# A change to a kernel

A Trainium2 kernel in Tile. Each change is traced through the code before it is run; then its result is given, and at the end why.

## The inputs

From the reference program:

~~~python
D_MODEL = 2048
BATCH = 1
SEQ = 256
DEPTH = 2
GRID_W = 64
MLA_HEADS = 8
Q_LORA = 512
KV_LORA = 512
QK_NOPE = 128
QK_ROPE = 64
V_HEAD = 128
ROPE_THETA = 10000.0
Q_BLOCK = 128
NA_HEADS = 8
NA_HEAD_DIM = 128
NA_KH = 8
NA_KW = 16
D_FF = 4 * D_MODEL
EPS = 1e-6
MLA_W = MLA_HEADS * V_HEAD
NA_W = NA_HEADS * NA_HEAD_DIM
IN_WIDTHS = (Q_LORA, KV_LORA, QK_ROPE, NA_W, NA_W, NA_W, D_MODEL, D_MODEL)
IN_SPLITS = tuple(int(v) for v in np.cumsum(IN_WIDTHS)[:-1])
IN_TOTAL = int(sum(IN_WIDTHS))
kernel_name = "hybrid_mla_natten_sqrelu_encoder"
_drawn_inputs = setup_inputs
def setup_inputs(seed: int = 0) -> dict:
    key = jax.random.key(seed)
    ks = jax.random.split(key, 16)
    f32 = jnp.float32
    def w(k, shape, fan_in):
        return jax.random.normal(k, shape, f32) * fan_in ** -0.5
    def gain(k, shape):
        return 1.0 + 0.01 * jax.random.normal(k, shape, f32)
    return {
        "x": jax.random.normal(ks[0], (BATCH, SEQ, D_MODEL), f32),
        "norm_mix": gain(ks[1], (DEPTH, D_MODEL)),
        "w_in": w(ks[2], (DEPTH, D_MODEL, IN_TOTAL), D_MODEL),
        "norm_qa": gain(ks[3], (DEPTH, Q_LORA)),
        "w_uq": w(ks[4], (DEPTH, Q_LORA, MLA_HEADS * (QK_NOPE + QK_ROPE)), Q_LORA),
        "norm_kva": gain(ks[5], (DEPTH, KV_LORA)),
        "w_ukv": w(ks[6], (DEPTH, KV_LORA, MLA_HEADS * (QK_NOPE + V_HEAD)), KV_LORA),
        "rpb": 0.02 * jax.random.normal(ks[7], (DEPTH, NA_HEADS, 2 * NA_KH - 1, 2 * NA_KW - 1), f32),
        "w_o_mla": w(ks[8], (DEPTH, MLA_W, D_MODEL), MLA_W),
        "w_o_na": w(ks[9], (DEPTH, NA_W, D_MODEL), NA_W),
        "w_out": w(ks[10], (DEPTH, D_MODEL, D_MODEL), D_MODEL),
        "norm_mlp": gain(ks[11], (DEPTH, D_MODEL)),
        "w_ff1": w(ks[12], (DEPTH, D_MODEL, D_FF), D_MODEL),
        "w_ff2": w(ks[13], (DEPTH, D_FF, D_MODEL), D_FF),
        "norm_final": gain(ks[14], (D_MODEL,)),
    }
def setup_inputs(seed=0):
    import zlib
    import numpy as np
    out = dict(_drawn_inputs(seed))
    spreads = {}
    factors = {'norm_mix': 8.0,
     'norm_qa': 8.0,
     'norm_kva': 8.0,
     'rpb': 8.0,
     'norm_mlp': 4.886,
     'norm_final': 5.589}
    for name, (base, spread) in spreads.items():
        noise = np.random.default_rng([zlib.crc32(name.encode()), seed]).standard_normal(out[name].shape)
        drawn = base * np.exp(spread * noise) if base else spread * noise
        out[name] = __import__('jax').numpy.asarray(drawn.astype(out[name].dtype))
    for name, factor in factors.items():
        out[name] = (out[name] * factor).astype(out[name].dtype)
    return out
~~~

## The kernel

This version passes the check below.

~~~python
from contextlib import ExitStack
import concourse.bass as bass
import concourse.tile as tile
from concourse import mybir
from concourse.masks import make_identity
from concourse._compat import with_exitstack
F32 = mybir.dt.float32
F32R = mybir.dt.float32r
AF = mybir.ActivationFunctionType
ALU = mybir.AluOpType
AX = mybir.AxisListType
P = 128
S = 256
D = 2048
DEPTH = 2
LORA = 512
HEADS = 8
NOPE, ROPE, VD = 128, 64, 128
GRID_W = 64
NA_KH, NA_KW = 8, 16
EPS = 1e-6
NEG = -1.0e30
RPB_W = 2 * NA_KW - 1
NC = D // P
C_Q, C_KV, C_KPE, C_QN, C_KN, C_VN, C_GA, C_GB = 0, 512, 1024, 1088, 2112, 3136, 4160, 6208
MLA_SCALE = float((NOPE + ROPE) ** -0.5)
NA_SCALE = float(128 ** -0.5)
G_MIX, G_MLP, G_QA, G_KVA, G_ALL = 0, 2 * NC, 4 * NC, 4 * NC + 8, 4 * NC + 16
NSLOT, SMALL, RBUFS, HBUFS = 52, 8, 3, 4
FIRST, SECOND = (3, 5), (2, 4, 6)
MIXED, MERGED = (1, 2, 3), (1, 2, 3)
ORDER = [0, 4, 1, 5, 2, 6, 3, 7]
SPACING, LAG1, LAG2 = 6, 13, 3
@with_exitstack
def trunk(ctx: ExitStack, tc: tile.TileContext, x, w_in, w_uq, w_ukv, rpb, w_o_mla, w_o_na,
          w_out, w_ff1, w_ff2, gains, gain_fin, cos, sin, turns, halves, mask, out):
    nc = tc.nc
    const = ctx.enter_context(tc.tile_pool(name="const", bufs=1))
    slots = ctx.enter_context(tc.tile_pool(name="slots", bufs=NSLOT))
    keep = ctx.enter_context(tc.tile_pool(name="keep", bufs=2))
    raws = ctx.enter_context(tc.tile_pool(name="raws", bufs=RBUFS))
    psum = ctx.enter_context(tc.tile_pool(name="psum", bufs=8, space=bass.MemoryType.PSUM))
    tmp = wpool = spool = None
    hbufs, smalls, strips = HBUFS, SMALL, False
    def bank():
        return psum.tile([P, 512], F32, tag="bank", name="bank", bufs=8)
    abank = bank
    def pair():
        return slots.tile([P, 512], F32R, tag="slot", name="pair")
    def wide():
        return slots.tile([P, 512], F32, tag="slot", name="wide")
    def small():
        return tmp.tile([P, S], F32, tag="small", name="small", bufs=smalls)
    keep.tile([P, 48], F32, name="phase", bufs=1)
    ident = const.tile([P, P], F32, name="ident")
    make_identity(nc, ident)
    ones = const.tile([P, P], F32, name="ones")
    nc.gpsimd.memset(ones, 1.0)
    mhalf = const.tile([P, 2], F32, name="mhalf")
    nc.gpsimd.memset(mhalf, -0.5)
    g_sb = const.tile([P, G_ALL], F32, name="g_sb")
    nc.scalar.dma_start(g_sb, gains)
    cos_sb = const.tile([P, S], F32, name="cos_sb")
    sin_sb = const.tile([P, S], F32, name="sin_sb")
    turn = const.tile([P, P], F32, name="turn")
    half = const.tile([P, 2], F32, name="half")
    mask_sb = const.tile([P, GRID_W], F32, name="mask_sb")
    def tables():
        for sb, src in ((mask_sb, mask), (cos_sb, cos), (sin_sb, sin), (turn, turns), (half, halves)):
            nc.sync.dma_start(sb, src)
    xt = [const.tile([P, D], F32, name=f"xt{t}") for t in range(2)]
    pending, queued, clock = [], [], [0, -100]
    def tick():
        clock[0] += 1
        for i, (ready, gen) in enumerate(pending):
            if ready <= clock[0]:
                advance(i)
                return
        if queued and clock[0] - clock[1] >= SPACING:
            clock[1] = clock[0]
            pending.append((clock[0], queued.pop(0)))
            advance(len(pending) - 1)
    def advance(i):
        gen = pending[i][1]
        lag = next(gen, None)
        if lag is None:
            pending.pop(i)
        else:
            pending[i] = (clock[0] + lag, gen)
    def drain():
        while pending or queued:
            if pending:
                clock[0] = max(clock[0], pending[0][0])
            tick()
    def start(gen, lag):
        pending.append((clock[0] + lag, gen))
    def have(acts, k):
        while acts[k] is None:
            advance(min(range(len(pending)), key=lambda i: pending[i][0]))
        return acts[k]
    def split(dst, src, scale=1.0):
        nc.scalar.activation(dst[:, :S], src, AF.Copy, scale=scale)
        if isinstance(scale, float) and scale == 1.0:
            nc.vector.tensor_tensor(dst[:, S:], src, dst[:, :S].bitcast(F32), op=ALU.subtract)
        else:
            nc.vector.scalar_tensor_tensor(dst[:, S:], src, scale, dst[:, :S].bitcast(F32),
                                           op0=ALU.mult, op1=ALU.subtract)
    def parts(src):
        hi, lo = (wpool.tile([P, 2048 if strips else 1024], F32R, tag=tag, name=tag,
                             bufs=3 if strips else hbufs)[:, :src.shape[-1]] for tag in ("hi", "lo"))
        nc.scalar.copy(hi, src)
        nc.vector.tensor_tensor(lo, src, hi.bitcast(F32), op=ALU.subtract)
        return hi, lo
    def weights(w, nk, c0, n, before=None):
        step = 2 if before else 4
        for k0 in range(0, nk, 2):
            if before:
                before(k0)
            if k0 % step == 0:
                raw = raws.tile([P, 2048], F32, tag="raw", name="raw", bufs=RBUFS)
                raw = raw[:, :step * n].rearrange("p (k n) -> p k n", n=n)
                nc.sync.dma_start(raw, w[k0 * P:(k0 + step) * P, c0:c0 + n].rearrange("(k p) n -> p k n", p=P))
                if strips:
                    his, los = (t.rearrange("p (k n) -> p k n", n=n) for t in parts(raw.rearrange("p k n -> p (k n)")))
            if strips:
                yield k0, his[:, k0 % 4:k0 % 4 + 2], los[:, k0 % 4:k0 % 4 + 2]
                continue
            hi = wpool.tile([P, 1024], F32R, tag="hi", name="hi", bufs=hbufs)
            lo = wpool.tile([P, 1024], F32R, tag="lo", name="lo", bufs=hbufs)
            hi, lo = (t[:, :2 * n].rearrange("p (k n) -> p k n", n=n) for t in (hi, lo))
            src = raw[:, k0 % step:k0 % step + 2]
            nc.scalar.copy(hi, src)
            nc.vector.tensor_tensor(lo, src, hi.bitcast(F32), op=ALU.subtract)
            yield k0, hi, lo
    def weights_twice(w, nk, c0, n):
        raw = raws.tile([P, 2048], F32, tag="raw", name="raw", bufs=RBUFS)
        raw = raw[:, :nk * n].rearrange("p (k n) -> p k n", n=n)
        nc.sync.dma_start(raw, w[:nk * P, c0:c0 + n].rearrange("(k p) n -> p k n", p=P))
        for k0 in range(0, nk, 8):
            hi = wpool.tile([P, 1024], F32R, tag="hi", name="hi", bufs=hbufs)
            lo = wpool.tile([P, 1024], F32R, tag="lo", name="lo", bufs=hbufs)
            hi, lo = (t.rearrange("p (k e n) -> p k e n", e=2, n=n) for t in (hi, lo))
            src = raw[:, k0:k0 + 8]
            for e in range(2):
                nc.scalar.copy(hi[:, :, e], src)
                nc.vector.tensor_tensor(lo[:, :, e], src, hi[:, :, e].bitcast(F32), op=ALU.subtract)
            hi, lo = (t.rearrange("p k e n -> p k (e n)") for t in (hi, lo))
            yield k0, hi, lo
    def mm_b(ps, wh, wl, a, first, last):
        nc.tensor.matmul(ps, wh, a, start=first, stop=False)
        nc.tensor.matmul(ps[:, :S], wl, a[:, :S], start=False, stop=last)
    def sides(a, t):
        if isinstance(a, list):
            return a[0][t], a[1][t]
        return a[:, t * P:(t + 1) * P], a[:, S + t * P:S + (t + 1) * P]
    def mm_a(ps, a, t, wh, wl, first, last):
        ah, al = sides(a, t)
        nc.tensor.matmul(ps, ah, wh, start=first, stop=False)
        nc.tensor.matmul(ps, ah, wl, start=False, stop=False)
        nc.tensor.matmul(ps, al, wh, start=False, stop=last)
    def group_a(ps, acts, k0, nk, wh, wl):
        for t in range(2):
            for k in range(2):
                for i, a in enumerate(sides(have(acts, k0 + k), t)):
                    nc.tensor.matmul(ps[t], a, wh[:, k], start=k0 + k + i == 0, stop=False)
            tick()
        for t in range(2):
            for k in range(2):
                nc.tensor.matmul(ps[t], sides(have(acts, k0 + k), t)[0], wl[:, k], start=False, stop=k0 + k == nk - 1)
        tick()
    def mm_3(ps, ah, al, bh, bl, first, last):
        nc.tensor.matmul(ps, ah, bh, start=first, stop=False)
        nc.tensor.matmul(ps, ah, bl, start=False, stop=False)
        nc.tensor.matmul(ps, al, bh, start=False, stop=last)
    def whole(ps):
        h = small()
        nc.scalar.copy(h, ps[:, S:])
        t = small()
        nc.vector.tensor_tensor(t, ps[:, :S], h, op=ALU.add)
        return t
    def gemm_a(w, c0, acts, evac):
        nk = len(acts)
        ps = [bank() for _ in range(2)]
        for k0, wh, wl in weights(w, nk, c0, 512):
            group_a(ps, acts, k0, nk, wh, wl)
        for t in range(2):
            evac(t, ps[t])
    def gemm_b(w, c0, acts, evac, before=None, ahead=None):
        nk = len(acts)
        ps = [bank() for _ in range(4)]
        for k0, wh, wl in weights(w, nk, c0, 512, before):
            for m in range(4):
                for k in range(2):
                    nc.tensor.matmul(ps[m], wh[:, k, m * P:(m + 1) * P], have(acts, k0 + k), start=k0 + k == 0, stop=False)
                tick()
            for m in range(4):
                for k in range(2):
                    nc.tensor.matmul(ps[m][:, :S], wl[:, k, m * P:(m + 1) * P], have(acts, k0 + k)[:, :S],
                                     start=False, stop=k0 + k == nk - 1)
        if ahead:
            ahead()
        for m in range(4):
            evac(m, ps[m])
    def rows_of(col):
        dg = [keep.tile([P, P], F32, tag="diag", name="diag", bufs=4) for _ in range(2)]
        for t in range(2):
            nc.vector.tensor_scalar_mul(dg[t], ident, col[:, t:t + 1])
        yield 8
        pb = abank()
        for t in range(2):
            nc.tensor.matmul(pb[:, t * P:(t + 1) * P], ones, dg[t], start=True, stop=True)
        row = keep.tile([P, S], F32, tag="rrow", name="rrow", bufs=4)
        nc.vector.tensor_copy(row, pb[:, :S])
        return row
    def root(v, width, name):
        nc.vector.tensor_scalar(v, v, 1.0 / width, EPS, op0=ALU.mult, op1=ALU.add)
        col = keep.tile([P, 2], F32, tag="rcol", name=name, bufs=6)
        nc.gpsimd.tensor_tensor(col, v, mhalf, op=ALU.pow)
        return col
    class Norm:
        def __init__(self, width):
            self.width, self.acc = width, None
        def add(self, t):
            if self.acc is None:
                self.acc = tmp.tile([P, S], F32, tag="acc", name="acc", bufs=2)
                nc.scalar.activation(self.acc, t, AF.Square)
                return
            sq = small()
            nc.scalar.activation(sq, t, AF.Square)
            nc.vector.tensor_tensor(self.acc, self.acc, sq, op=ALU.add)
        def scales(self):
            ps = abank()
            for t in range(2):
                nc.tensor.matmul(ps[:, 2 * t:2 * t + 2], self.acc[:, t * P:(t + 1) * P], ones[:, :2],
                                 start=True, stop=True)
            v = keep.tile([P, 2], F32, tag="var", name="var", bufs=2)
            nc.vector.tensor_copy(v, ps[:, 0:4:2])
            self.col = root(v, self.width, "col")
            self.row = yield from rows_of(self.col)
    class RowNorm:
        def __init__(self):
            self.sums = keep.tile([P, 2, 4], F32, tag="sums", name="sums", bufs=2)
        def add(self, t, c4):
            junk = keep.tile([P, 512], mybir.dt.bfloat16, tag="junk", name="junk", bufs=1)
            nc.scalar.activation(junk, xt[t][:, c4 * 512:(c4 + 1) * 512], AF.Square,
                                 accum_out=self.sums[:, t, c4:c4 + 1])
        def scale(self):
            v = keep.tile([P, 2], F32, tag="var", name="var", bufs=2)
            nc.vector.tensor_reduce(v, self.sums, axis=AX.X, op=ALU.add)
            self.col = root(v, D, "col")
        def scales(self):
            self.scale()
            self.half = keep.tile([P, 2], F32, tag="rcol", name="half", bufs=6)
            nc.vector.tensor_scalar_mul(self.half, self.col, 0.5)
            self.row = yield from rows_of(self.col)
    def sums_of(f):
        s = wide()
        a11, a21, a12, a22 = (f[:, i * P:(i + 1) * P] for i in range(4))
        s1, s2, s3, s4 = (s[:, i * P:(i + 1) * P] for i in range(4))
        nc.vector.tensor_tensor(s1, a21, a22, op=ALU.add)
        nc.vector.tensor_tensor(s2, s1, a11, op=ALU.subtract)
        nc.vector.tensor_tensor(s4, a12, s2, op=ALU.subtract)
        nc.vector.tensor_tensor(s3, a21, a11, op=ALU.subtract)
        return s
    def forms(blocks, pairs, sums):
        for j in pairs:
            s = sums_of(blocks[j])
            h, lw = pair(), pair()
            nc.scalar.copy(h, s)
            nc.vector.tensor_tensor(lw, s, h.bitcast(F32), op=ALU.subtract)
            sums[j] = h, lw
            yield 6
    def blocks(acts, sums, pairs):
        def get(j):
            a = [have(acts, 2 * j + i) for i in range(2)]
            hi, lo = ([x[:, o + t * P:o + (t + 1) * P] for x in a for t in range(2)] for o in (0, S))
            if j in pairs:
                for v, x in zip((hi, lo), have(sums, j)):
                    v += [x[:, i * P:(i + 1) * P] for i in range(4)]
            return hi, lo
        return get
    def turned_pair(src, c, dst, j, strassen, take):
        tp = abank()
        for i in range(2):
            for t in range(2):
                nc.tensor.transpose(tp[:, (2 * i + t) * P:(2 * i + t + 1) * P],
                                    src(t)[:, (2 * c + i) * P:(2 * c + i + 1) * P], ident)
        f = [wide()]
        take(f[0], tp)
        if strassen:
            f.append(sums_of(f[0]))
        hi, lo = [], []
        for src in f:
            h, lw = pair(), pair()
            nc.scalar.copy(h, src)
            nc.vector.tensor_tensor(lw, src, h.bitcast(F32), op=ALU.subtract)
            hi += [h[:, i * P:(i + 1) * P] for i in range(4)]
            lo += [lw[:, i * P:(i + 1) * P] for i in range(4)]
        dst[j] = hi, lo
        return
        yield
    def gemm_s(w, c0, get, order, pairs, evac):
        b, count, total = {}, {}, {i: 0 for i in range(1, 9)}
        for j in order:
            for i in (range(1, 8) if j in pairs else (2, 3, 4, 8)):
                total[i] += 3 if j in pairs else 6
        def mm(i, x, y):
            if i not in b:
                b[i], count[i] = bank(), 0
            count[i] += 1
            nc.tensor.matmul(b[i], x, y, start=count[i] == 1, stop=count[i] == total[i])
        def products(*todo):
            for n, (i, ah, al, wh, wl) in enumerate(todo):
                mm(i, ah, wh)
                mm(i, al, wh)
                if n % 2:
                    tick()
            for i, ah, al, wh, wl in todo:
                mm(i, ah, wl)
        def cut(src):
            out, step = [], 2048 if strips else 1024
            for c in range(0, src.shape[-1], step):
                hi, lo = parts(src[:, c:min(c + step, src.shape[-1])])
                out += [(hi[:, i:i + 512], lo[:, i:i + 512]) for i in range(0, hi.shape[-1], 512)]
            return out
        first = next(j for j in order if j in pairs)
        for j in order:
            raw = raws.tile([P, 2048], F32, tag="raw", name="raw", bufs=RBUFS)
            nc.sync.dma_start(raw.rearrange("p (k n) -> p k n", n=1024),
                              w[2 * j * P:(2 * j + 2) * P, c0:c0 + 1024].rearrange("(k p) n -> p k n", p=P))
            if j not in pairs:
                ws = cut(raw)
                ah, al = get(j)
                products(*((i, ah[2 * k + t], al[2 * k + t], *ws[2 * k + side])
                           for k in range(2) for i, t, side in ((2, 0, 1), (3, 0, 0), (4, 1, 1), (8, 1, 0))))
                continue
            if j == first:
                drain()
            if strips:
                whole_ts = spool.tile([P, 2048], F32, tag="sums", name="sums", bufs=1)
                ts = whole_ts[:, :1024], whole_ts[:, 1024:]
            else:
                ts = [tmp.tile([P, 1024], F32, tag="pp", name="sums", bufs=2) for _ in range(2)]
            t1, t3, t2, t4 = (s[:, i:i + 512] for s in ts for i in range(0, 1024, 512))
            nc.vector.tensor_tensor(ts[0].rearrange("p (a n) -> p a n", a=2),
                                    raw[:, :512].rearrange("p (a n) -> p a n", a=1).to_broadcast([P, 2, 512]),
                                    raw[:, 512:1536].rearrange("p (a n) -> p a n", a=2), op=ALU.subtract)
            nc.vector.tensor_tensor(t2, raw[:, 1024:1536], t1, op=ALU.subtract)
            nc.vector.tensor_tensor(t4, raw[:, 1536:], t2, op=ALU.subtract)
            w11, w22, w21 = cut(raw[:, 512:])
            w1, w3, w2, w4 = cut(whole_ts) if strips else cut(ts[0]) + cut(ts[1])
            (a11, _, a12, a22, s1, s2, s3, s4), (l11, _, l12, l22, r1, r2, r3, r4) = get(j)
            products((1, a11, l11, *w11), (2, a12, l12, *w21), (3, s4, r4, *w22), (5, s1, r1, *w1),
                     (7, s3, r3, *w3), (6, s2, r2, *w2), (4, a22, l22, *w4))
        r11, r22, r12, r21 = (wide() for _ in range(4))
        add = lambda o, a, c: nc.vector.tensor_tensor(o, a, c, op=ALU.add)
        nc.scalar.copy(r11, b[1])
        add(r22, r11, b[6])
        add(r12, r22, b[5])
        add(r21, r22, b[7])
        add(r22, r21, b[5])
        add(r12, r12, b[3])
        add(r11, r11, b[2])
        add(r22, r22, b[8])
        add(r21, r21, b[4])
        evac({(0, 1): r11, (0, 0): r12, (1, 1): r21, (1, 0): r22})
    def turned(src, c4, dst, scale, sums, pairs):
        for c in range(0, 4, 2):
            tp = abank()
            for i in range(2):
                for t in range(2):
                    nc.tensor.transpose(tp[:, (2 * i + t) * P:(2 * i + t + 1) * P],
                                        src(t)[:, (c + i) * P:(c + i + 1) * P], ident)
            j = 2 * c4 + c // 2
            if j in pairs:
                f = wide()
                for i in range(2):
                    nc.scalar.activation(f[:, i * S:(i + 1) * S], tp[:, i * S:(i + 1) * S], AF.Copy,
                                         scale=scale(2 * j + i))
            for i in range(2):
                a = pair()
                if j in pairs:
                    split(a, f[:, i * S:(i + 1) * S])
                else:
                    split(a, tp[:, i * S:(i + 1) * S], scale(2 * j + i))
                dst[2 * j + i] = a
            if j in pairs:
                sums[j] = f
            yield 1
    def turned_x(c4, dst, g0, sums):
        return turned(lambda t: xt[t][:, c4 * 512:(c4 + 1) * 512], c4, dst,
                      lambda c: g_sb[:, g0 + c:g0 + c + 1], sums, MIXED)
    def normed(norm, src, g):
        a = pair()
        split(a, src, g_sb[:, g:g + 1])
        norm.add(src)
        return a
    def rope(t, put):
        pr = abank()[:, :S]
        nc.tensor.matmul(pr, turn, t, start=True, stop=True)
        u = small()
        nc.vector.tensor_tensor(u, pr, sin_sb, op=ALU.mult)
        nc.vector.tensor_tensor(t, t, cos_sb, op=ALU.mult)
        nc.vector.tensor_tensor(t, t, u, op=ALU.add)
        put(t)
        return
        yield
    def softmax_pv(s, scale, vt, j, put):
        nmx = tmp.tile([P, 2], F32, tag="nmx", name="nmx", bufs=4)
        nc.vector.tensor_reduce(nmx, s, axis=AX.X, op=ALU.max, negate=True)
        if scale != 1.0:
            nms = tmp.tile([P, 2], F32, tag="nmx", name="nms", bufs=4)
            nc.vector.tensor_scalar_mul(nms, nmx, scale)
            nmx = nms
        p = tmp.tile([P, 2, S], F32, tag="sp", name="p", bufs=3)
        sm = tmp.tile([P, 2], F32, tag="sm", name="sm", bufs=4)
        for b in range(2):
            nc.scalar.activation(p[:, b], s[:, b], AF.Exp, bias=nmx[:, b:b + 1], scale=scale,
                                 accum_out=sm[:, b:b + 1])
        inv = tmp.tile([P, 2], F32, tag="inv", name="inv", bufs=4)
        nc.vector.reciprocal(inv, sm)
        for b in range(2):
            nc.vector.tensor_scalar_mul(p[:, b], p[:, b], inv[:, b:b + 1])
        yield LAG1
        pt = abank().rearrange("p (k q) -> p k q", k=2)
        for k in range(2):
            for b in range(2):
                nc.tensor.transpose(pt[:, k, b * P:(b + 1) * P], p[:, b, k * P:(k + 1) * P], ident)
        pp = tmp.tile([P, 2, 512], F32R, tag="pp", name="pp", bufs=2)
        nc.scalar.copy(pp[:, :, :S], pt)
        nc.vector.tensor_tensor(pp[:, :, S:], pt, pp[:, :, :S].bitcast(F32), op=ALU.subtract)
        yield LAG2
        po = abank()[:, :S]
        js = slice(j * P, (j + 1) * P)
        for k in range(2):
            mm_3(po, vt[k][0][:, js], vt[k][1][:, js], pp[:, k, :S], pp[:, k, S:], k == 0, k == 1)
        o = pair()
        split(o, po)
        put(o)
    def values(ps, col, t):
        vh = slots.tile([P, 512], F32R, tag="slot", name="vh")
        vl = slots.tile([P, 512], F32R, tag="slot", name="vl")
        nc.scalar.activation(vh, ps, AF.Copy, scale=col[:, t:t + 1])
        nc.vector.scalar_tensor_tensor(vl, ps, col[:, t:t + 1], vh.bitcast(F32),
                                       op0=ALU.mult, op1=ALU.subtract)
        return vh, vl
    def to_pair(norm, dst):
        def evac(m, ps):
            t = whole(ps)
            nc.vector.tensor_tensor(t, t, norm.row, op=ALU.mult)
            dst[m] = pair()
            split(dst[m], t)
        return evac
    def na_head(l, h, q, k, vt, put):
        mb = tmp.tile([P, 6, GRID_W], F32, tag="mb", name="mb", bufs=2)
        for e in range(2):
            src = rpb[l, h, 5 - e]
            nc.gpsimd.dma_start(
                mb[e * 64:(e + 1) * 64],
                bass.AP(tensor=src.tensor, offset=src.offset + 15,
                        ap=[[RPB_W - 1, GRID_W], [GRID_W * RPB_W, 6], [1, GRID_W]]))
        nc.gpsimd.tensor_tensor(mb, mb, mask_sb.rearrange("p (o k) -> p o k", o=1).to_broadcast(
            [P, 6, GRID_W]), op=ALU.add)
        ps_s = abank().rearrange("p (b k) -> p b k", b=2)
        for b in range(2):
            mm_3(ps_s[:, b], q[:, b * P:(b + 1) * P], q[:, S + b * P:S + (b + 1) * P],
                 k[:, :S], k[:, S:], True, True)
        s = tmp.tile([P, 2, S], F32, tag="sp", name="s", bufs=3)
        for b in range(2):
            nc.vector.scalar_tensor_tensor(
                s[:, b], ps_s[:, b], NA_SCALE, mb[:, 2 - 2 * b:6 - 2 * b].rearrange("p i k -> p (i k)"),
                op0=ALU.mult, op1=ALU.add)
        yield from softmax_pv(s, 1.0, vt, h % 4, put)
    def mla_head(h, qn, qr, kn, ke, vt, put):
        ps_s = abank().rearrange("p (b k) -> p b k", b=2)
        for b in range(2):
            bs, ls = slice(b * P, (b + 1) * P), slice(S + b * P, S + (b + 1) * P)
            mm_3(ps_s[:, b], qn[:, bs], qn[:, ls], kn[:, :S], kn[:, S:], True, False)
            mm_3(ps_s[:, b], qr[0][:, bs], qr[0][:, ls], ke[:, :S], ke[:, S:], False, True)
        yield from softmax_pv(ps_s, MLA_SCALE, vt, h % 2, put)
    def key_pe(ke):
        def put(t):
            for e in range(2):
                ke[e] = pair()
                split(ke[e], t, half[:, e:e + 1])
        return put
    def query_pe(qr):
        def put(t):
            qr[0] = pair()
            split(qr[0], t)
        return put
    def setter(dst, h):
        def put(o):
            dst[h] = o
        return put
    norm = RowNorm()
    xg, xf4 = [None] * NC, [None] * (NC // 2)
    def load(c4):
        for t in range(2):
            nc.sync.dma_start(xt[t][:, c4 * 512:(c4 + 1) * 512], x[t * P:(t + 1) * P, c4 * 512:(c4 + 1) * 512])
    def enter(k0):
        if k0 == 0:
            load(0)
        if 2 <= k0 <= 6:
            load(k0 // 2)
        if k0 % 4 == 0:
            enter.gen = turned_x(k0 // 4, xg, G_MIX, xf4)
        next(enter.gen)
        if k0 % 4:
            for t in range(2):
                norm.add(t, k0 // 4)
        if k0 == 8:
            tables()
    for l in range(DEPTH):
        half_a = ExitStack()
        hbufs, smalls, strips = HBUFS, SMALL, False
        wpool = half_a.enter_context(tc.tile_pool(name="wpool", bufs=4, reuse_waits="tile"))
        tmp = half_a.enter_context(tc.tile_pool(name="tmp", bufs=2, reuse_waits="tile"))
        wi = w_in[l]
        mix = norm
        def scaled(mix=mix, first=l == 0):
            if first:
                start(mix.scales(), 0)
            if not hasattr(mix, "row"):
                drain()
        att_na, ke = [None] * HEADS, [None] * 2
        for g in range(2):
            qn, kn = [None] * 4, [None] * 4
            gemm_b(wi, C_QN + g * 512, xg, to_pair(mix, qn), enter if l == g == 0 else None,
                   scaled if g == 0 else None)
            gemm_b(wi, C_KN + g * 512, xg, to_pair(mix, kn))
            ps = [bank() for _ in range(2)]
            for k0, wh, wl in weights(wi, NC, C_VN + g * 512, 512):
                group_a(ps, xg, k0, NC, wh, wl)
                tick()
            vt = [values(ps[t], mix.col, t) for t in range(2)]
            for j in range(4):
                h = g * 4 + j
                queued.append(na_head(l, h, qn[j], kn[j], vt, setter(att_na, h)))
        nq, nkv = Norm(LORA), Norm(LORA)
        cq, ckv = [None] * 4, [None] * 4
        def latent(dst, n, g0):
            def evac(m, ps):
                t = whole(ps)
                nc.vector.tensor_tensor(t, t, mix.row, op=ALU.mult)
                dst[m] = normed(n, t, g0 + m)
            return evac
        gemm_b(wi, C_Q, xg, latent(cq, nq, G_QA + 4 * l))
        start(nq.scales(), 10)
        xs4 = [None] * (NC // 2)
        start(forms(xf4, MIXED, xs4), 10)
        gemm_b(wi, C_KV, xg, latent(ckv, nkv, G_KVA + 4 * l))
        start(nkv.scales(), 10)
        ps = bank()
        for k0, wh, wl in weights_twice(wi, NC, C_KPE, ROPE):
            for k in range(8):
                mm_b(ps, wh[:, k], wl[:, k], xg[k0 + k], k0 + k == 0, k0 + k == NC - 1)
        t = whole(ps)
        nc.vector.tensor_tensor(t, t, mix.row, op=ALU.mult)
        start(rope(t, key_pe(ke)), 8)
        part, other = {}, {}
        def gate(th, g):
            def evac(r):
                for i in range(2):
                    for t in range(2):
                        nc.scalar.activation(r[t, i], r[t, i], AF.Tanh, scale=mix.half[:, t:t + 1])
                        th[t, 2 * g + i] = r[t, i]
            return evac
        def local(c4):
            def merge(t, ps):
                m = part[t, c4]
                nc.vector.scalar_tensor_tensor(m, m, 1.0, ps, op0=ALU.add, op1=ALU.mult)
            gemm_a(w_o_na[l], c4 * 512, att_na, merge)
        mixed = blocks(xg, xs4, MIXED)
        gemm_s(wi, C_GB, mixed, ORDER, MIXED, gate(part, 0))
        local(0)
        local(1)
        gemm_s(wi, C_GB + 1024, mixed, ORDER, MIXED, gate(part, 1))
        for g in range(2):
            gemm_s(wi, C_GA + g * 1024, mixed, ORDER, MIXED, gate(other, g))
        att = [None] * HEADS
        for g in range(4):
            qn, kn, qr = [None] * 2, [None] * 2, [None]
            wk = [(wh[:, k], wl[:, k]) for _, wh, wl in weights(w_uq[l], 4, g * 384, 384) for k in range(2)]
            ps = bank()
            for k in range(4):
                mm_b(ps, wk[k][0][:, 2 * NOPE:], wk[k][1][:, 2 * NOPE:], cq[k], k == 0, k == 3)
            tick()
            t = whole(ps)
            nc.vector.tensor_tensor(t, t, nq.row, op=ALU.mult)
            start(rope(t, query_pe(qr)), 7)
            for m in range(2):
                ps = bank()
                ms = slice(m * NOPE, (m + 1) * NOPE)
                for k in range(4):
                    mm_b(ps, wk[k][0][:, ms], wk[k][1][:, ms], cq[k], k == 0, k == 3)
                    if k % 2:
                        tick()
                to_pair(nq, qn)(m, ps)
            wk = [(wh[:, k], wl[:, k]) for _, wh, wl in weights(w_ukv[l], 4, g * 512, 512) for k in range(2)]
            for m in range(2):
                ps = bank()
                ms = slice(m * 256, m * 256 + NOPE)
                for k in range(4):
                    mm_b(ps, wk[k][0][:, ms], wk[k][1][:, ms], ckv[k], k == 0, k == 3)
                    if k % 2:
                        tick()
                to_pair(nkv, kn)(m, ps)
            vv = lambda w: w.rearrange("p (h x) -> p h x", x=NOPE + VD)[:, :, NOPE:]
            vt = []
            for t in range(2):
                ps = bank()[:, :2 * VD]
                for k in range(4):
                    mm_a(ps, ckv[k], t, vv(wk[k][0]), vv(wk[k][1]), k == 0, k == 3)
                    if k % 2:
                        tick()
                v = pair()
                split(v, ps, nkv.col[:, t:t + 1])
                vt.append((v[:, :S], v[:, S:]))
            for j in range(2):
                h = g * 2 + j
                queued.append(mla_head(h, qn[j], qr, kn[j], ke[j], vt, setter(att, h)))
        local(2)
        local(3)
        mg, ms4, mf4 = [None] * NC, [None] * (NC // 2), [None] * (NC // 2)
        for c4 in range(4):
            def merge(t, ps):
                m, h = part[t, c4], other[t, c4]
                nc.vector.scalar_tensor_tensor(h, h, 1.0, ps, op0=ALU.add, op1=ALU.mult)
                nc.vector.tensor_tensor(m, m, h, op=ALU.add)
                if t == 1:
                    start(turned(lambda t, c4=c4: part[t, c4], c4, mg, lambda c: 0.5, mf4, MERGED), 4)
            gemm_a(w_o_mla[l], c4 * 512, att, merge)
            if c4 == 2:
                start(forms(mf4, MERGED, ms4), 4)
        half_a.close()
        last = l == DEPTH - 1
        half_b = ExitStack()
        strips = True
        spool = half_b.enter_context(tc.tile_pool(name="spool", bufs=1, reuse_waits="tile"))
        wpool = half_b.enter_context(tc.tile_pool(name="wpool2", bufs=4, reuse_waits="tile"))
        tmp = half_b.enter_context(tc.tile_pool(name="tmp2", bufs=2, reuse_waits="tile"))
        mlp = RowNorm()
        xg = [None] * (NC // 2)
        def gained(j):
            def take(f, tp):
                for i in range(2):
                    c = G_MLP + l * NC + 2 * j + i
                    nc.scalar.activation(f[:, i * S:(i + 1) * S], tp[:, i * S:(i + 1) * S], AF.Copy,
                                         scale=g_sb[:, c:c + 1])
            return take
        for g in range(2):
            def residual(r):
                for i in range(2):
                    c4 = 2 * g + i
                    for t in range(2):
                        xs = xt[t][:, c4 * 512:(c4 + 1) * 512]
                        nc.vector.tensor_tensor(xs, xs, r[t, i], op=ALU.add)
                        mlp.add(t, c4)
                    for c in range(2):
                        start(turned_pair(lambda t, c4=c4: xt[t][:, c4 * 512:(c4 + 1) * 512], c, xg, 2 * c4 + c,
                                          2 * c4 + c in FIRST, gained(2 * c4 + c)), 4)
            gemm_s(w_out[l], g * 1024, blocks(mg, ms4, MERGED), ORDER, MERGED, residual)
        mlp.scale()
        norm = RowNorm()
        nxt, nxt4 = [None] * NC, [None] * (NC // 2)
        def counted(c4):
            for t in range(2):
                norm.add(t, c4)
            if not last:
                start(turned_x(c4, nxt, G_MIX + (l + 1) * NC, nxt4), 4)
        NB = 4
        for b in range(NB):
            hid = [None] * (NC // 2)
            for g in range(2):
                def relu2(r):
                    for i in range(2):
                        for t in range(2):
                            nc.scalar.activation(r[t, i], r[t, i], AF.Relu, scale=mlp.col[:, t:t + 1])
                    for i in range(2):
                        for c in range(2):
                            j = 4 * g + 2 * i + c
                            start(turned_pair(lambda t, i=i: r[t, i], c, hid, j, j in SECOND,
                                              lambda f, tp: nc.scalar.activation(f, tp, AF.Square)), 2)
                gemm_s(w_ff1[l], b * D + g * 1024, lambda j: have(xg, j), range(8), FIRST, relu2)
            if last and b == NB - 1:
                gfin = [wide() for _ in range(4)]
                for c4 in range(4):
                    nc.gpsimd.dma_start(gfin[c4], gain_fin[:, c4 * 512:(c4 + 1) * 512].to_broadcast([P, 512]))
            w2 = w_ff2[l][b * D:(b + 1) * D, :]
            for g in range(1 if b == NB - 1 else 2):
                def residual2(r):
                    for i in range(2):
                        for t in range(2):
                            xs = xt[t][:, g * 1024 + i * 512:g * 1024 + (i + 1) * 512]
                            if b < NB - 1:
                                nc.gpsimd.dma_start(xs, r[t, i], accum_op=ALU.add)
                            else:
                                nc.vector.tensor_tensor(xs, xs, r[t, i], op=ALU.add)
                        if b == NB - 1:
                            counted(2 * g + i)
                gemm_s(w2, g * 1024, lambda j: have(hid, j), range(8), SECOND, residual2)
            if b == NB - 1:
                rows = [[v[2 * k:2 * k + 2] for v in h] for h in hid for k in range(2)]
                for c4 in range(2, 4):
                    def residual3(t, ps):
                        xs = xt[t][:, c4 * 512:(c4 + 1) * 512]
                        nc.vector.tensor_tensor(xs, ps, xs, op=ALU.add)
                        if t:
                            counted(c4)
                    gemm_a(w2, c4 * 512, rows, residual3)
        xg, xf4 = nxt, nxt4
        if not last:
            start(norm.scales(), 10)
        half_b.close()
    drain()
    norm.scale()
    for c4 in range(4):
        for t in range(2):
            cs = slice(c4 * 512, (c4 + 1) * 512)
            o = wide()
            nc.vector.scalar_tensor_tensor(o, xt[t][:, cs], norm.col[:, t:t + 1], gfin[c4],
                                           op0=ALU.mult, op1=ALU.mult)
            nc.sync.dma_start(out[t * P:(t + 1) * P, cs], o)
def _constants():
    import numpy as np
    inv = np.float32(1.0) / np.power(10000.0, np.arange(0, ROPE, 2) / ROPE).astype(np.float32)
    ang = (np.arange(S, dtype=np.float32)[:, None] * inv[None, :]).astype(np.float64)
    cos, sin = np.cos(ang).T, np.sin(ang).T
    cos = np.tile(cos, (4, 1)).astype(np.float32)
    sin = np.tile(np.concatenate([-sin, sin]), (2, 1)).astype(np.float32)
    p = np.arange(P)
    turns = (p[:, None] == (p ^ 32)[None, :]).astype(np.float32)
    halves = np.stack([p < 64, p >= 64], axis=1).astype(np.float32)
    c = np.arange(GRID_W)
    start = np.clip(c - NA_KW // 2, 0, GRID_W - NA_KW)[:, None]
    ok = (c[None, :] >= start) & (c[None, :] < start + NA_KW)
    mask = np.where(ok, 0.0, NEG).astype(np.float32)
    return {"cos": cos, "sin": sin, "turns": turns, "halves": halves, "mask": np.concatenate([mask, mask])}
def kernel(x, norm_mix, w_in, norm_qa, w_uq, norm_kva, w_ukv, rpb, w_o_mla, w_o_na, w_out,
           norm_mlp, w_ff1, w_ff2, norm_final):
    import numpy as np
    import concourse.bacc as bacc
    from concourse.bass_utils import run_bass_kernel_spmd
    cols = lambda a: np.asarray(a).reshape(-1, P).T
    gains = np.ascontiguousarray(np.concatenate(
        [cols(a) for a in (norm_mix, norm_mlp, norm_qa, norm_kva)], axis=1))
    rpb = np.asarray(rpb)
    rpb = np.broadcast_to(rpb[:, :, :, None, :], rpb.shape[:3] + (GRID_W, RPB_W))
    ins = {
        "x": np.ascontiguousarray(np.asarray(x).reshape(S, D)), "w_in": w_in, "w_uq": w_uq,
        "w_ukv": w_ukv, "rpb": rpb, "w_o_mla": w_o_mla, "w_o_na": w_o_na, "w_out": w_out,
        "w_ff1": w_ff1, "w_ff2": w_ff2, "gains": gains,
        "gain_fin": np.asarray(norm_final).reshape(1, D), **_constants(),
    }
    w_uq = np.asarray(w_uq).reshape(DEPTH, LORA, HEADS // 2, 2, NOPE + ROPE)
    ins["w_uq"] = np.concatenate([w_uq[..., :NOPE].reshape(DEPTH, LORA, HEADS // 2, 2 * NOPE),
                                  w_uq[..., NOPE:].reshape(DEPTH, LORA, HEADS // 2, 2 * ROPE)],
                                 axis=-1).reshape(DEPTH, LORA, HEADS * (NOPE + ROPE))
    nc = bacc.Bacc("TRN2", target_bir_lowering=False, num_devices=1, dynamic_dma_scratch_size=8192)
    arrays, args = {}, []
    for name, a in ins.items():
        a = np.ascontiguousarray(a)
        arrays[f"in_{name}"] = a
        args.append(nc.dram_tensor(f"in_{name}", a.shape, mybir.dt.from_np(a.dtype), kind="ExternalInput").ap())
    args.append(nc.dram_tensor("out_0", (S, D), F32, kind="ExternalOutput").ap())
    with tile.TileContext(nc, schedule_with_timeline_sim=True) as tc:
        trunk(tc, *args)
    r = run_bass_kernel_spmd(nc, [arrays], core_ids=[0])
    return np.asarray(r.results[0]["out_0"]).reshape(1, S, D)
~~~

## The check

Each version is built for the chip and then run in the instruction-level simulator with its race detector on. The run must end, and the outputs must be finite and agree with the reference within bounds. A version can fail by a data race, a semaphore race, a deadlock, NaN or inf, wrong values, a read of memory that it has not written, or a refusal by the build. The simulator fills memory that was never written with NaN and refuses most reads of bytes that still belong to an earlier tile. Tile gives a tile its slot at its first write; tiles of one tag take their slots in the order in which the code first writes them, while other ready work may be reordered; a deadlock over slots is found when the kernel is built.

## Change 1, to the kernel above

~~~diff
--- before.py
+++ after.py
@@ -26,10 +26,10 @@
 MLA_SCALE = float((NOPE + ROPE) ** -0.5)
 NA_SCALE = float(128 ** -0.5)
 G_MIX, G_MLP, G_QA, G_KVA, G_ALL = 0, 2 * NC, 4 * NC, 4 * NC + 8, 4 * NC + 16
-NSLOT, SMALL, RBUFS, HBUFS = 52, 8, 3, 4
+NSLOT, SMALL, RBUFS, HBUFS = 54, 8, 3, 4
 FIRST, SECOND = (3, 5), (2, 4, 6)
-MIXED, MERGED = (1, 2, 3), (1, 2, 3)
-ORDER = [0, 4, 1, 5, 2, 6, 3, 7]
+MIXED, MERGED = (0, 1, 2, 3), (1, 2, 3)
+ORDER = [4, 5, 0, 1, 6, 2, 3, 7]
 SPACING, LAG1, LAG2 = 6, 13, 3
 @with_exitstack
 def trunk(ctx: ExitStack, tc: tile.TileContext, x, w_in, w_uq, w_ukv, rpb, w_o_mla, w_o_na,
@@ -757,7 +757,7 @@
     ins["w_uq"] = np.concatenate([w_uq[..., :NOPE].reshape(DEPTH, LORA, HEADS // 2, 2 * NOPE),
                                   w_uq[..., NOPE:].reshape(DEPTH, LORA, HEADS // 2, 2 * ROPE)],
                                  axis=-1).reshape(DEPTH, LORA, HEADS * (NOPE + ROPE))
-    nc = bacc.Bacc("TRN2", target_bir_lowering=False, num_devices=1, dynamic_dma_scratch_size=8192)
+    nc = bacc.Bacc("TRN2", target_bir_lowering=False, num_devices=1, dynamic_dma_scratch_size=4096)
     arrays, args = {}, []
     for name, a in ins.items():
         a = np.ascontiguousarray(a)
~~~

### Trace

1. Hunks in order.
 - `NSLOT` 52 to 54: pool `slots`, tag "slot", [P, 512] fp32, 2048 bytes per partition each.
 - `MIXED` gains pair 0: touches `turned_x`, `xf4`, `xs4`, `forms` and the four gate `gemm_s` calls.
 - `ORDER` becomes [4, 5, 0, 1, 6, 2, 3, 7]: gate gemms and `w_out`; touches the order of `raw`, hi/lo, "pp"/"sums" tiles and PSUM banks.
 - `dynamic_dma_scratch_size` 8192 to 4096: the scratch for GpSimd-issued DMAs.

2. Space. Slots grow by 2 * 2048 = 4096 bytes and the scratch gives back 8192 - 4096 = 4096, so the sum per partition is unchanged. No other tile changes shape or count. The Trainium skill describes this scratch as a per-partition SBUF carveout, which makes the exchange even.

3. Is the smaller scratch enough? The GpSimd DMAs are the `mb` loads (64 * 6 = 384 runs of 256 bytes), the `accum_op` adds (128 rows of 2 KiB) and the `gain_fin` broadcasts (128 rows). With rings spread over 16 partitions at 16 bytes a descriptor, 4096 bytes hold 16 * 256 = 4096 descriptors per ring, or 2048 if tx and rx were to halve it; 384 fits either way. The builder's own minimum is not printed, so a small risk remains.

4. Does the slot count hold at the gates? After the forms: `xg` 16, `xs4` 4 * 2 = 8, `att_na` 8 (still read by `local(2)`, `local(3)`), `cq` 4, `ckv` 4, `ke` 2, making 42. Gate evacuations keep 4 each: 46, 50, then 54 at the third gemm (`gate(other, 0)`). The old count was 40 + 12 = 52, equal to the old constant; the new one is exactly 54. At the fourth, `r11` waits for a slot from `xg`/`xs4`, whose last readers are matmuls issued earlier into banks already owned. No cycle.

5. Earlier peaks. In the NA phase: `xg` 16, `xf4` 4, two groups of 12 (`qn`, `kn`, `vt`), `att_na` 8, at most 52 even if all overlapped. During the latents group 0 is gone (about 88 ticks in group 1): 16 + 4 + 12 + 8 + 4 = 44, plus 3 for one form. Each form ends with two slots for one `f`. At the end of layer 0's MLP: `hid` 16 + 6 = 22, `r` 4, half of `nxt` 8, `nxt4` 4, total 38. All below 54.

6. Who writes `xf4[0]`? `turned` at c4=0, c=0 has j=0, now in pairs, and runs `sums[j] = f` before its yield. `enter` at k0=0 calls `load(0)` then `next(enter.gen)`. In layer 1 `counted(0)` starts it, and all `xg` are consumed by C_QN before `forms` begins. `forms` therefore finds `blocks[0]` filled.

7. Group counts in `gemm_s`. Gates: banks 1, 5, 6, 7 get 4 * 3 = 12 matmuls; banks 2, 3, 4 get 4 * 3 + 4 * 6 = 36; bank 8 gets 4 * 6 = 24. The code sums `total` over the same `order`, and a non-pair issues 2 values of k times 3 per bank. Start and stop are correct, one group per bank, and every b[1..8] exists.

8. Banks. For the gates `first` is 0, after 4 and 5; for `w_out` it is 1, after 4, 5, 0. Only banks 2, 3, 4, 8 are held before that, leaving 4 for `abank` users. `if j == first: drain()` empties `pending` and `queued` before banks 1, 5, 6, 7 are taken, and nothing is started within the loop. Later ticks find nothing.

9. Does `w_out` meet an absent operand at j=4? `have(mg, 8)` would advance `pending` only if the entry were still empty; `turned` for c4=2 was started by its `merge` at t == 1, and j=5 needs its second half. Pair 0 is ready, and pair 6 (c4=3) comes after the drain. `forms(mf4)` needs pairs 1 to 3, from c4 0 and 1, which precede it. These generators use only `slots` and PSUM, so the closed `tmp` is not touched.

10. Adjacent pairs are new (0,1 and 2,3). Without strips one pair uses 2 + 2 = 4 hi and 4 lo, filling `hbufs` = 4; the next pair's first hi waits on the previous products, already issued to PE. The two "pp" tiles are freed by the preceding `cut`. With strips, a pair uses 2 of 3 hi, and "sums" with one buffer is freed by `cut(whole_ts)`. Every wait points backwards in program order.

11. Values. The Strassen-style identity holds per pair, and `get` appends s1..s4 wherever j is in `MIXED`. One more pair adds slight rounding to a hi/lo product feeding tanh; the check's bound is not printed, but three pairs already pass.

12. Weighing. The tightest new access is the third gate's `wide()` at slot 54 of 54, closed by the count in step 4. Residual risks are the scratch size and tolerance. The forecast is a pass.

Verdict before the run: it passes the check (chance of passing: 82 in 100).

### Result

The version passed the check. It also gave the right result on a Trainium2 chip.

## Why change 1 passed

A near version deadlocked:

~~~text
DeadlockException: Deadlock detected!
Tile wide_3397 (needed by I-3401, InstTensorTensor from kernel.py::356) is waiting for a slot of tag 'slot' of pool 'slots' (bufs=52); all of that tag's slots are held by pair_1052, pair_110, pair_1108, pair_113, pair_1188, pair_148, pair_151, pair_1708, pair_1774, pair_1830, pair_1860, pair_1870, pair_1881, pair_1892, pair_190, pair_1921, pair_193, pair_1983, pair_1984, pair_2030, pair_2031, pair_2068, pair_2069, pair_2115, pair_2116, pair_2138, pair_2148, pair_2159, pair_2170, pair_228, pair_2298, pair_2301, pair_231, pair_265, pair_268, pair_303, pair_306, pair_340, pair_343, pair_373, pair [cut]
[cut]
~~~

From that version to this one:

~~~diff
--- before.py
+++ after.py
@@ -27,7 +27,7 @@
 NA_SCALE = float(128 ** -0.5)
 G_MIX, G_MLP, G_QA, G_KVA, G_ALL = 0, 2 * NC, 4 * NC, 4 * NC + 8, 4 * NC + 16
-NSLOT, SMALL, RBUFS, HBUFS = 52, 8, 3, 4
+NSLOT, SMALL, RBUFS, HBUFS = 54, 8, 3, 4
 FIRST, SECOND = (3, 5), (2, 4, 6)
-MIXED, MERGED = (0, 1, 2, 3), (0, 1, 2, 3)
+MIXED, MERGED = (0, 1, 2, 3), (1, 2, 3)
 ORDER = [4, 5, 0, 1, 6, 2, 3, 7]
 SPACING, LAG1, LAG2 = 6, 13, 3
@@ -758,5 +758,5 @@
                                   w_uq[..., NOPE:].reshape(DEPTH, LORA, HEADS // 2, 2 * ROPE)],
                                  axis=-1).reshape(DEPTH, LORA, HEADS * (NOPE + ROPE))
-    nc = bacc.Bacc("TRN2", target_bir_lowering=False, num_devices=1, dynamic_dma_scratch_size=8192)
+    nc = bacc.Bacc("TRN2", target_bir_lowering=False, num_devices=1, dynamic_dma_scratch_size=4096)
     arrays, args = {}, []
     for name, a in ins.items():
~~~

The tightest place is the third gate `gemm_s`, the first with `gate(other, g)`. Held before the gates: `xg` 16, `xs4` 8 with four pairs in `MIXED`, `att_na` 8, `cq` 4, `ckv` 4, `ke` 2, so 42. Two gates leave 4 results each, giving 50. The third needs four more `wide()` tiles: exactly 54, which `NSLOT` = 54 supplies.

The near version had the same `MIXED` with `bufs=52`. There `r11` and `r22` take the last two slots. `r12`, first written by `add(r12, r22, b[5])`, finds none. That fits `wide_3397`, needed by an `InstTensorTensor`. The message does not name the variable, so `r12` is likely. The cycle: `xg` and `xs4` are still needed by the fourth gate's matmuls, and that gate cannot obtain all its PSUM banks until the third gate's adds have read theirs. The starting kernel had three pairs: 40 + 12 = 52, just enough.

The extra 2 * 2048 bytes are paid by the scratch going from 8192 to 4096. Dropping pair 0 from `MERGED` acts only after the gates, so it likely plays no part in this deadlock; it was not run alone.

The deciding rule is the slot rule of the message and the stated allocation at first write: live tiles of one tag may not exceed `bufs` unless a holder can still be released.

The trace in hindsight. Step 4 decided it: 42, 46, 50, 54 against 54, with 52 for the starting kernel, and the near version's message fits the same count.

One false number, in step 5: "about 88 ticks in group 1". C_QN and C_KN give 8 * 4 = 32 each, and the value loop gives 8 * (3 + 1) = 32, so 96. The conclusion that group 0 is gone holds all the more.

Step 3 rested on a guessed ring layout and an unprinted builder minimum. The build, the simulator and the chip run settle that 4096 suffices here. Step 11 left the tolerance open; the pass settles it for these inputs.

To carry over. When a change adds a pair to `MIXED`, recount every live tile of the shared tag at the latest phase where the new tiles are still needed, including results of each completed gate, and compare with `bufs`. If slots are added, also find the bytes that pay for them.
